# A change to a kernel

A Trainium2 kernel in Tile. Each change is traced through the code before it is run; then its result is given, and at the end why.

## The inputs

From the reference program:

~~~python
D_MODEL = 1024
BATCH = 1
SEQ = 1024
DEPTH = 1
SSM_WIDTH = D_MODEL // 4
SSM_GROUP = 16
SSM_GROUPS = SSM_WIDTH // SSM_GROUP
SSM_STATE = 64
RET_HEAD_DIM = 64
RET_WIDTH = D_MODEL // 4
RET_HEADS = RET_WIDTH // RET_HEAD_DIM
RET_CHUNK = 128
ATT_HEAD_DIM = 64
ATT_WIDTH = D_MODEL // 2
ATT_HEADS = ATT_WIDTH // ATT_HEAD_DIM
DILATED_BRANCHES = ((128, 1), (512, 4), (2048, 16))
ATT_BLOCK = 128
MIX_WIDTH = SSM_WIDTH + RET_WIDTH + ATT_WIDTH
IN_WIDTH = SSM_WIDTH + 4 * RET_WIDTH + 3 * ATT_WIDTH
D_FF = 4 * D_MODEL
DEEPNORM_ALPHA = (2 * DEPTH) ** 0.25
DEEPNORM_BETA = (8 * DEPTH) ** -0.25
LN_EPS = 1e-5
DT_MIN = 1e-3
DT_MAX = 1e-1
kernel_name = "hymba_s5_retnet_longnet_deepnorm"
_first_inputs = setup_inputs
_narrow_inputs = setup_inputs
~~~

The reference program's inputs, by name, type and shape:

~~~text
x: float32 [1, 1024, 1024]
w_in: float32 [1, 1024, 2816]
ssm_lambda_re: float32 [1, 16, 64]
ssm_lambda_im: float32 [1, 16, 64]
ssm_b_re: float32 [1, 16, 64, 16]
ssm_b_im: float32 [1, 16, 64, 16]
ssm_c_re: float32 [1, 16, 16, 64]
ssm_c_im: float32 [1, 16, 16, 64]
ssm_d: float32 [1, 256]
ssm_log_dt: float32 [1, 16]
ssm_w_glu: float32 [1, 256, 256]
ssm_b_glu: float32 [1, 256]
ssm_out_norm: float32 [1, 256]
ret_out_norm: float32 [1, 256]
attn_out_norm: float32 [1, 512]
w_out: float32 [1, 1024, 1024]
ln1_w: float32 [1, 1024]
ln1_b: float32 [1, 1024]
mlp_w1: float32 [1, 1024, 4096]
mlp_w2: float32 [1, 4096, 1024]
ln2_w: float32 [1, 1024]
ln2_b: float32 [1, 1024]
~~~

## The kernel

This version passes the check below. Parts that the changes do not touch are left out, as marked.

~~~python
import math
from contextlib import ExitStack
import numpy as np
import concourse.bass as bass
import concourse.tile as tile
from concourse import mybir
from concourse._compat import with_exitstack
from concourse.masks import make_identity
F32 = mybir.dt.float32
F32R = mybir.dt.float32r
I32 = mybir.dt.int32
AF = mybir.ActivationFunctionType
ALU = mybir.AluOpType
PSUM = bass.MemoryType.PSUM
S = 1024
D = 1024
FF = 4096
NKT = D // 128
EPS = 1e-5
ALPHA = 2.0 ** 0.25
NH = 8
NU = 32
LAG = 2
AHEAD = 2
LN2_HI = 0.693359375
LN2_LO = math.log(2.0) - LN2_HI
LOG2E = 1.0 / math.log(2.0)
MAGIC = 12582912.0
TWO_PI = 2.0 * math.pi
PI_A = 6.28125
PI_B = float(np.float32(0.0019340515136718750))
PI_C = TWO_PI - PI_A - PI_B
GELU_C = math.sqrt(2.0 / math.pi)
RET_LG = [math.log(1.0 - 2.0 ** (-5.0 - h)) for h in range(4)]
def shape_tables():
    qi = np.arange(128)[:, None]
    x = np.arange(S)[None, :]
    d = 896 + qi - x
    mult = ((d <= 128).astype(np.float64) + ((d % 4 == 0) & (d <= 512)) + (d % 16 == 0))
    ok = (d >= 0) & (mult > 0)
    lnc = np.log(np.where(ok, mult, 1.0))
    bias = np.stack([np.where(ok, 2.0 ** -(h + 1.0) * d - lnc, 1e30) for h in range(NH)])
    i = np.arange(128)
    df = i[None, :] - i[:, None]
    dm = np.stack([np.where(df >= 0, np.exp(np.maximum(df, 0) * lg), 0.0) for lg in RET_LG])
    dmat = dm.reshape(2, 2, 128, 128).transpose(2, 1, 0, 3)
    zeta = np.concatenate([np.repeat(np.exp((127.0 - i) * lg)[:, None], 64, 1) for lg in RET_LG], 1)
# ... lines 48 to 52 left out
class Clock:
    def __init__(self):
        self.t = {}
        self.done = {}
        self.psum = {}
        self.wait = {}
        self.dma = 0.0
    @staticmethod
    def span(ap):
        pitch = max(1, ap.ap[0][0])
        lo = ap.offset % pitch if ap.space != bass.MemoryType.DRAM else 0
        hi = lo + sum((n - 1) * abs(st) for st, n in list(ap.ap)[1:]) + 1
        return (ap.tensor.name, lo, hi) if ap.space != bass.MemoryType.DRAM else (ap.tensor.name, 0, 1 << 40)
    def ready(self, aps):
        r = 0.0
        for ap in aps:
            n, lo, hi = self.span(ap)
            for a, b, t in self.done.get(n, ()):
                if a < hi and b > lo:
                    r = max(r, t)
        return r
    def op(self, eng, cost, ins, out, lat=0.12):
        start = max(self.t.get(eng, 0.0), self.ready(ins))
        names = [ap.tensor.name for ap in list(ins) + list(out)]
        for n in names:
            if n in self.wait:
                start = max(start, self.wait.pop(n))
        end = start + cost
        self.t[eng] = end
        self.note(out, end + lat)
        for n in names:
            if n in self.psum:
                self.psum[n][0] = max(self.psum[n][0], end)
        return end
    def note(self, out, end):
        for ap in out:
            n, lo, hi = self.span(ap)
            keep = [d for d in self.done.get(n, ()) if not (lo <= d[0] and d[1] <= hi)]
            self.done[n] = keep + [(lo, hi, end)]
    def bank(self, ap, tag, bufs):
        q = self.psum.setdefault("#" + tag, [])
        cell = [0.0]
        q.append(cell)
        self.psum[ap.tensor.name] = cell
        if len(q) > bufs:
            self.wait[ap.tensor.name] = q.pop(0)[0] + 0.1
class Engine:
    def __init__(self, eng, name, clock):
        self.eng, self.name, self.clock = eng, name, clock
    def cost(self, m, out, ins, kw):
        n = int(np.prod(out.shape[1:]))
        if self.name == "act":
            return 0.2 + 0.00083 * n + (0.28 if kw.get("accum_out") is not None else 0.0)
        if self.name == "pool":
            if kw.get("op") == ALU.pow:
                return 0.13 + 0.15 * n
            return 0.13 + 0.0021 * n
        if m == "reciprocal":
            return 0.1 + 0.0063 * n
        fast = m in ("tensor_copy", "tensor_scalar", "tensor_scalar_mul", "tensor_scalar_add") and ins[0].space != PSUM
        return 0.1 + (0.00052 if fast else 0.00104) * n
    def __getattr__(self, m):
        fn = getattr(self.eng, m)
        def call(*a, **kw):
            r = fn(*a, **kw)
            is_ap = lambda v: hasattr(v, "tensor") and hasattr(v, "offset")
            out = [v for k, v in kw.items() if k in ("out", "accum_out") and is_ap(v)]
            ins = [v for k, v in kw.items() if k not in ("out", "accum_out") and is_ap(v)]
            pos = [v for v in a if is_ap(v)]
            if "out" not in kw:
                out.insert(0, pos.pop(0))
            ins = pos + ins
            c = self.clock
            if m == "dma_start":
                q = c.op(self.name, 0.06 if self.name == "sp" else 1.0, [], [])
                c.dma = max(c.dma, q, c.ready(ins)) + int(np.prod(out[0].shape)) * 4 / 330e3
                c.note(out, c.dma + 2.0)
            else:
                c.op(self.name, self.cost(m, out[0], ins or out, kw), ins, out)
            return r
        return call
class Stream:
    def __init__(self, clock):
        self.clock = clock
        self.flags = set()
        self.parts = []
    def add(self, gen, first=False):
        self.parts.insert(0 if first else len(self.parts), [gen, None])
    def when(self, part):
        w = part[1]
        if isinstance(w, str):
            return 0.0 if w in self.flags else None
        return self.clock.ready(w) if w else 0.0
    def advance(self):
        now = self.clock.t.get("pe", 0.0) + 0.05
        best = None
        for part in self.parts:
            r = self.when(part)
            if r is None:
                continue
            r = max(r, now)
            if best is None or r < best[0] - 1e-9:
                best = (r, part)
        if best is None:
            raise RuntimeError("waiting for %s" % [q[1] for q in self.parts])
        part = best[1]
        try:
            part[1] = next(part[0])
        except StopIteration:
            self.parts.remove(part)
    def until(self, *flags):
        while not all(n in self.flags for n in flags):
            self.advance()
@with_exitstack
def trunk_kernel(ctx: ExitStack, tc: tile.TileContext, t_in, out):
    nc = tc.nc
    clock = Clock()
    pe, act, dve, pool, sp = (Engine(e, n, clock) for e, n in (
        (nc.tensor, "pe"), (nc.scalar, "act"), (nc.vector, "dve"), (nc.gpsimd, "pool"), (nc.sync, "sp")))
    G = lambda n: t_in[n]
    x_d = G("x")[0]
    w_in = G("w_in")[0]
    w_out = G("w_out")[0]
    w1_d = G("mlp_w1")[0]
    w2_d = G("mlp_w2")[0]
    out_d = out[0]
    ctx.enter_context(tc.manual_schedule())
    cst = ctx.enter_context(tc.tile_pool(name="cst", bufs=1))
    bigp = ctx.enter_context(tc.tile_pool(name="bigp", bufs=1))
    up = ctx.enter_context(tc.tile_pool(name="up", bufs=NU))
    hp = ctx.enter_context(tc.tile_pool(name="hp", bufs=4))
    sm = ctx.enter_context(tc.tile_pool(name="sm", bufs=2))
    pp = ctx.enter_context(tc.tile_pool(name="pp", bufs=8, space=PSUM))
    dram = ctx.enter_context(tc.tile_pool(name="dram", bufs=1, space=bass.MemoryType.DRAM))
    mix_d = dram.tile([8, 128, S], F32, name="mix_d")
    st_ = Stream(clock)
    flag = st_.flags.add
    def U(shape, dt=F32, name="u"):
        return up.tile(shape, dt, tag="u", name=name)
    def H(shape, dt=F32, name="h"):
        return hp.tile(shape, dt, tag="h", name=name)
    def PM(shape=(128, 512)):
        t = pp.tile(list(shape), F32, tag="main", bufs=3, name="pm")
        clock.bank(t, "main", 3)
        return t
    def PS(shape=(128, 512), name="ps"):
        t = pp.tile(list(shape), F32, tag="side", bufs=5, name=name)
        clock.bank(t, "side", 5)
        return t
    def f(ap):
        return ap.bitcast(F32)
    def tt(eng, o, a, b, op):
        eng.tensor_tensor(out=o, in0=a, in1=b, op=op)
    def stt(o, a, s, b, op0, op1):
        dve.scalar_tensor_tensor(out=o, in0=a, scalar=s, in1=b, op0=op0, op1=op1)
    def tsc(o, a, s1, s2, op0, op1):
        dve.tensor_scalar(out=o, in0=a, scalar1=s1, scalar2=s2, op0=op0, op1=op1)
    M, A_, SUB = ALU.mult, ALU.add, ALU.subtract
    def mm(ps, a, b, start, stop):
        n = int(np.prod(b.shape[1:]))
        nc.tensor.matmul(ps, a, b, start=start, stop=stop)
        clock.op("pe", max(0.112, n * 0.000415) if a.dtype == F32R else max(0.21, n * 0.00166), [a, b], [ps])
    def tr(ps, a, idn):
        nc.tensor.transpose(ps, a, idn)
        clock.op("pe", 0.108, [a], [ps])
    def mm3(ps, ah, al, bh, bl, first, last):
        mm(ps, ah, bh, first, False)
        mm(ps, ah, bl, False, False)
        mm(ps, al, bh, False, last)
    ident = cst.tile([128, 128], F32, name="ident")
    make_identity(nc, ident)
    ones = cst.tile([128, 128], F32, name="ones")
    pool.memset(ones, 1.0)
    nhalf = cst.tile([128, 1], F32, name="nhalf")
    pool.memset(nhalf, -0.5)
    cols = cst.tile([128, 24], F32, name="cols")
    rss = cols[:, 16:24]
    retw, ssmw, bglu, attw = cols[:, 0:2], cols[:, 2:4], cols[:, 4:6], cols[:, 8:12]
    def w_dma(src, shape):
        raw = U(shape, name="wraw")
        sp.dma_start(out=raw, in_=src)
        return raw
    def w_split(raw, shape, hi=None, lo=None, eng=None, scale=None):
        hi = U(shape, F32R, "whi") if hi is None else hi
        lo = U(shape, F32R, "wlo") if lo is None else lo
        if scale is not None:
            act.activation(hi, raw, AF.Copy, scale=scale)
            stt(lo, raw, scale, f(hi), M, SUB)
        else:
            act.copy(hi, raw)
            tt(eng or pool, lo, raw, f(hi), SUB)
        return hi, lo
    def kp_view(src):
        return src.rearrange("(k p) c -> p k c", p=128)
    def units_chunk(c0):
        return [(kp_view(w_in[a * 512:(a + 1) * 512, c0:c0 + 256]), [128, 4, 256]) for a in range(2)]
    def units_tile(src, c0):
        return [(kp_view(src[:, c0:c0 + 128]), [128, NKT, 128])]
    XA = bigp.tile([128, NKT, S], F32R, tag="A", name="XA")
    XB = bigp.tile([128, NKT, S], F32R, tag="B", name="XB")
    def split_tokens(src, hi, lo):
        for a in range(2):
            ps = PS((128, 4, 128), "ps_x")
            for i in range(4):
                k = 4 * a + i
                tr(ps[:, i], src[:, k * 128:(k + 1) * 128], ident)
            h = hi(a)
            act.copy(h, ps)
            tt(dve, lo(a), ps, f(h), SUB)
    def split_x(t):
        split_tokens(xts[t], lambda a: XA[:, 4 * a:4 * a + 4, t * 128:(t + 1) * 128],
                     lambda a: XB[:, 4 * a:4 * a + 4, t * 128:(t + 1) * 128])
    def tm_groups(hl, evac, pre=None):
        for tp in range(4):
            ps = PM((128, 2, 256))
            for i in range(2):
                t = 2 * tp + i
                tok = slice(t * 128, (t + 1) * 128)
                if pre:
                    yield from pre(t)
                for k in range(NKT):
                    wh, wl = hl[k // 4]
                    yield [XB[:, k, tok], wl]
                    mm3(ps[:, i], XA[:, k, tok], XB[:, k, tok], wh[:, k % 4], wl[:, k % 4], k == 0, k == NKT - 1)
            evac(tp, ps)
    def fm_groups(hl, evac):
        wh, wl = hl[0]
        for th in range(2):
            ps = PM()
            tok = slice(th * 512, (th + 1) * 512)
            for k in range(NKT):
                yield [wl]
                mm3(ps, wh[:, k], wl[:, k], XA[:, k, tok], XB[:, k, tok], k == 0, k == NKT - 1)
            evac(th, ps)
    def u_groups(hl, evac):
        for jp in range(4):
            ps = PM((128, 2, 256))
            for i in range(2):
                j = 2 * jp + i
                for k in range(NKT):
                    wh, wl = hl[k // 4]
                    yield [wl]
                    mm3(ps[:, i], XA[:, k, j::8], XB[:, k, j::8], wh[:, k % 4], wl[:, k % 4], k == 0, k == NKT - 1)
            evac(jp, ps)
    def dense(jobs):
        raws, hls = {}, {}
        def dma(j):
            if j < len(jobs):
                raws[j] = [w_dma(*u) for u in jobs[j][0]]
        def split(j):
            if j < len(jobs):
                hls[j] = [w_split(r, u[1]) for r, u in zip(raws.pop(j), jobs[j][0])]
# ... lines 305 to 318 left out
    T = {}
    def ev_rv(tp, ps):
        if tp == 0:
            T["rv"] = [U([128, 4, 256], name=f"rv{a}") for a in range(2)]
        act.copy(T["rv"][tp // 2][:, 2 * (tp % 2):2 * (tp % 2) + 2], ps)
    def ev_rg(tp, ps):
        if tp == 0:
            T["sg"] = [U([128, 4, 256], name=f"sg{a}") for a in range(2)]
        th = H([128, 2, 256], name="rgth")
        act.activation(th, ps, AF.Tanh, scale=0.5)
        stt(T["sg"][tp // 2][:, 2 * (tp % 2):2 * (tp % 2) + 2], th, 1.0, ps, A_, M)
    def ev_rq(p):
        def g(th, ps):
            if th == 0:
                T["rq", p] = U([128, S], name=f"rq{p}")
                T["rqx", p] = U([128, S], name=f"rqx{p}")
            act.copy(T["rq", p][:, th * 512:(th + 1) * 512], ps)
            tt(dve, T["rqx", p][:, th * 512:(th + 1) * 512].rearrange("p (n q) -> p n q", q=128),
               ps.rearrange("p (n q) -> p n q", q=128),
               xiT[:, p:p + 1, :].to_broadcast([128, 4, 128]), M)
        return g
    def ev_rk(p):
        def g(th, ps):
            if th == 0:
                T["rk", p] = U([128, S], name=f"rk{p}")
            act.mul(T["rk", p][:, th * 512:(th + 1) * 512], ps, 0.125)
        return g
    def ev_u(jp, ps):
        if jp == 0:
            T["u2"] = [U([128, 8, 128], name=f"u2{a}") for a in range(2)]
        for a in range(2):
            act.copy(T["u2"][a].rearrange("p g (j h) -> p j g h", j=8)[:, 2 * jp:2 * jp + 2],
                     ps.rearrange("p j (g h) -> p j g h", g=16)[:, :, 8 * a:8 * a + 8])
    def ev_av(c):
        def g(tp, ps):
            if c == 0:
                if tp == 0:
                    T["V", 0] = [U([128, 2, 4, 2, 64], F32R, "v") for _ in range(4)]
                hi, lo = (T["V", 0][tp][:, :, :, s] for s in range(2))
                pv = ps.rearrange("p t (h d) -> p t h d", h=4)
                act.copy(hi, pv)
                tt(dve, lo, pv, f(hi), SUB)
            else:
                if tp == 0:
                    T["V1"] = [U([128, 4, 256], name="v1") for _ in range(2)]
                act.copy(T["V1"][tp // 2][:, 2 * (tp % 2):2 * (tp % 2) + 2], ps)
        return g
    def ev_qk(p, kind, scale):
        def g(th, ps):
            if th == 0:
                T[kind, p] = U([128, S], name=kind)
            act.mul(T[kind, p][:, th * 512:(th + 1) * 512], ps, scale)
        return g
    xts = []
    def load_x(t):
        xt = U([128, D], name="xt")
        for a in range(2):
            sp.dma_start(out=xt[:, a * 512:(a + 1) * 512], in_=x_d[t * 128:(t + 1) * 128, a * 512:(a + 1) * 512])
        xts.append(xt)
    load_x(0)
    def rv_groups(hl):
        def pre(t):
            for u in ((0, 1) if t == 0 else (t + 1,) if t < 7 else ()):
                yield [xts[u]]
                split_x(u)
                if u + 4 < 8:
                    load_x(u + 4)
        return tm_groups(hl, ev_rv, pre)
# ... lines 387 to 393 left out
    def qk_jobs(p):
        return [(units_tile(w_in, 1280 + 128 * p), lambda hl: fm_groups(hl, ev_qk(p, "aq", -0.125)), None),
                (units_tile(w_in, 1792 + 128 * p), lambda hl: fm_groups(hl, ev_qk(p, "ak", 1.0)), f"qk{p}")]
# ... lines 397 to 407 left out
    sp.dma_start(out=tabs, in_=G("c_tabs"))
    def small_loads():
        dq = pool
        dq.dma_start(out=retw, in_=G("ret_out_norm")[0].rearrange("(k p) -> p k", p=128))
        dq.dma_start(out=ssmw, in_=G("ssm_out_norm")[0].rearrange("(k p) -> p k", p=128))
        dq.dma_start(out=bglu, in_=G("ssm_b_glu")[0].rearrange("(k p) -> p k", p=128))
        dq.dma_start(out=attw, in_=G("attn_out_norm")[0].rearrange("(k p) -> p k", p=128))
    cut = [U([128, S], name="par"), 0]
    def carve(*shape, rows=128):
        n = int(np.prod(shape))
        if cut[1] + n > S:
            cut[:] = [U([128, S], name="par"), 0]
        v = cut[0][:rows, cut[1]:cut[1] + n]
        cut[1] += n
        names = "abcd"[:len(shape)]
        if len(shape) > 1:
            v = v.rearrange(f"p ({' '.join(names)}) -> p {' '.join(names)}", **dict(zip(names, shape)))
        return v
    def ssm_params():
# ... lines 427 to 433 left out
        for dst, src in ((bre, "ssm_b_re"), (bim, "ssm_b_im")):
# ... lines 435 to 437 left out
        for ri, src in enumerate(("ssm_c_re", "ssm_c_im")):
# ... lines 439 to 448 left out
        ps = PS((128, 3, 8), "ps_prm")
# ... lines 450 to 457 left out
        def dexp(o, x):
            tsc(w_r, x, -87.0, 88.0, ALU.max, ALU.min)
            tsc(w_n, w_r, LOG2E, MAGIC, M, A_)
            dve.tensor_scalar_add(w_n, w_n, -MAGIC)
            stt(w_r, w_n, -LN2_HI, w_r, M, A_)
            stt(w_r, w_n, -LN2_LO, w_r, M, A_)
            dve.tensor_scalar_mul(w_q, w_r, 1.0 / 40320)
            for k in (5040.0, 720.0, 120.0, 24.0, 6.0, 2.0, 1.0):
                stt(w_q, w_q, 1.0 / k, w_r, A_, M)
            tsc(w_e, w_n, 127.0, float(1 << 23), A_, M)
            dve.tensor_copy(w_i, w_e)
            stt(o, w_q, 1.0, w_i.bitcast(F32), A_, M)
# ... lines 470 to 493 left out
        for _ in range(2):
# ... lines 495 to 497 left out
        PR, PI = carve(9, 8), carve(9, 8)
# ... lines 499 to 503 left out
        def cpow(orr, oi, ar, ai, br, bi, n):
            a_r, a_i = (v.unsqueeze(1).to_broadcast([128, n, 8]) for v in (ar, ai))
            tt(dve, wp1[:, :n], br, a_r, M)
            tt(dve, wp2[:, :n], bi, a_i, M)
            tt(dve, orr, wp1[:, :n], wp2[:, :n], SUB)
            tt(dve, wp1[:, :n], br, a_i, M)
            tt(dve, wp2[:, :n], bi, a_r, M)
            tt(dve, oi, wp1[:, :n], wp2[:, :n], A_)
# ... lines 512 to 539 left out
        QR, QI = carve(12, 8), carve(12, 8)
# ... lines 541 to 551 left out
        V = [U([128, 8, 8, 16], name=f"V{i}") for i in range(2)]
        vw = U([128, 8, 8, 16], name="vw")
        def cmul(o_r, o_i, pr, pi, br, bi, w, op_r, op_i):
            tt(dve, o_r, pr, br, M)
            tt(dve, w, pi, bi, M)
            tt(dve, o_r, o_r, w, op_r)
            tt(dve, o_i, pr, bi, M)
            tt(dve, w, pi, br, M)
            tt(dve, o_i, o_i, w, op_i)
        def pw(k):
            return (v[:, k].unsqueeze(2).to_broadcast([128, 8, 16]) for v in (PR, PI))
# ... lines 563 to 573 left out
        C = carve(2, 8, 16)
        ps = PS((128, 2, 128), "ps_c")
# ... lines 576 to 587 left out
        for ri, src in enumerate((bbr, bbi)):
# ... lines 589 to 619 left out
    def ssm():
# ... lines 621 to 623 left out
        QR, QI = T.pop("Q")
        UT = [U([128, 8, 128], name=f"UT{a}") for a in range(2)]
# ... lines 626 to 632 left out
        X = [U([128, 8, 16, 8], name=f"X{ri}") for ri in range(2)]
# ... lines 634 to 645 left out
        def cstep(dr, di, sr, si, qr, qi, n):
            q_r, q_i = (v.unsqueeze(2).to_broadcast([128, 8, n]) for v in (qr, qi))
            a, b, c, d = (w[:, :, :n] for w in w4)
            tt(dve, a, sr, q_r, M)
            tt(dve, b, si, q_i, M)
            tt(dve, c, sr, q_i, M)
            tt(dve, d, si, q_r, M)
            tt(dve, a, a, b, SUB)
            tt(dve, c, c, d, A_)
            tt(dve, dr, dr, a, A_)
            tt(dve, di, di, c, A_)
# ... lines 657 to 660 left out
        CR = [carve(8, 16) for ri in range(2)]
# ... lines 662 to 712 left out
        sp.dma_start(out=wg, in_=kp_view(G("ssm_w_glu")[0]))
# ... lines 714 to 742 left out
        ps = PS((128, 8, 64), "ps_rs")
# ... lines 744 to 749 left out
    def retention():
# ... lines 751 to 754 left out
        R = [U([128, 4, 2, 128], name=f"R{a}") for a in range(2)]
# ... lines 756 to 758 left out
        for np_ in range(4):
# ... lines 760 to 809 left out
            mv = sm.tile([128, 2, 4, 2], F32, name="mv")
            for i in range(2):
                for h in range(4):
                    st = sm.tile([128, 6], F32, bufs=4, name="st")
                    dve.bn_stats(st, po[:, i, h * 64:(h + 1) * 64])
                    dve.bn_aggr(mv[:, i, h], st)
            rst = sm.tile([128, 2, 4], F32, name="rst")
# ... lines 817 to 837 left out
        for n in ("rv", "sg", ("rq", 0), ("rq", 1), ("rqx", 0), ("rqx", 1), ("rk", 0), ("rk", 1)):
            T.pop(n)
        flag("ret")
    SQ = cst.tile([128, S], F32, name="SQ")
    def attention():
        stk = {}
        def stack(h):
            p, e = h // 2, h % 2
            b, ob = slice(64 * e, 64 * e + 64), slice(64 - 64 * e, 128 - 64 * e)
            aq, ak = T["aq", p], T["ak", p]
            Qs, KH = U([128, S], F32R, "Qs"), U([128, S], F32R, "KH")
            if e == 0:
                T["KL", p] = U([128, S], F32R, "KL")
            KL = T["KL", p] if e == 0 else T.pop(("KL", p))
            act.copy(Qs[b], aq[b])
            tt(pool, Qs[ob], aq[b], f(Qs[b]), SUB)
            act.copy(KH[b], ak[b])
            dve.tensor_copy(KH[ob], f(KH[b]))
            tt(pool, KL[b], ak[b], f(KH[b]), SUB)
            bias = U([128, S], name="abias")
            sp.dma_start(out=bias, in_=G("c_bias")[h])
            stk[h] = (Qs, KH, KL, bias)
        def scores():
            i_ = 0
            for h in range(NH):
                if h == 0:
                    yield "qk0"
                    stack(0)
                Qs, KH, KL, bias = stk.pop(h)
                b = slice(64 * (h % 2), 64 * (h % 2) + 64)
                for m in range(4):
                    if i_ >= 2:
                        yield f"val{i_ - 2}"
                    Pn = []
                    for i in range(2):
                        qb = 2 * m + i
                        n = (qb + 1) * 128
                        q = slice(qb * 128, (qb + 1) * 128)
                        s = U([128, S], name="s")
                        mn = sm.tile([128, 2], F32, bufs=6, name="mn")
                        for c0 in range(0, n, 512):
                            c1 = min(n, c0 + 512)
                            yield [Qs, KL, KH, bias]
                            ps = PS(name="ps_s")
                            mm(ps[:, :c1 - c0], Qs[:, q], KH[:, c0:c1], True, False)
                            mm(ps[:, :c1 - c0], Qs[b, q], KL[b, c0:c1], False, True)
                            off = (7 - qb) * 128
                            dve.tensor_tensor_reduce(
                                out=s[:, c0:c1], in0=ps[:, :c1 - c0], in1=bias[:, off + c0:off + c1], scale=1.0,
                                scalar=3e38 if c0 == 0 else mn[:, 0:1], op0=ALU.add, op1=ALU.min,
                                accum_out=mn[:, c0 // 512:c0 // 512 + 1])
                        Pn.append((s, mn, n))
                    for s, mn, n in Pn:
                        c = (n - 1) // 512
                        yield [mn]
                        l = sm.tile([128, 2], F32, bufs=6, name="l")
                        act.activation(s[:, :n], s[:, :n], AF.Exp, scale=-1.0, bias=mn[:, c:c + 1], accum_out=l[:, 0:1])
                        yield [l]
                        dve.reciprocal(l[:, 1:2], l[:, 0:1])
                        dve.tensor_scalar_mul(s[:, :n], s[:, :n], l[:, 1:2])
                    T["P", i_] = [v[0] for v in Pn]
                    flag(f"P{i_}")
                    i_ += 1
                    if m == AHEAD and h + 1 < NH:
                        if h % 2:
                            yield f"qk{h // 2 + 1}"
                        stack(h + 1)
        def values():
            pend = []
            def pv():
                pt, po, i_, h, m, kp = pend.pop(0)
                p, e = h // 2, h % 2
                V = T["V", h // 4]
                yield [pt]
                for kb in range(2):
                    q0 = 128 * kb if kp == m else 0
                    v = V[kp][:, kb, h % 4].rearrange("p s d -> p (s d)")
                    mm(po[:, q0:256], v, pt[:, 0, kb, q0:], kp == 0 and kb == 0, False)
                    mm(po[:, q0:256], v, pt[:, 1, kb, q0:], False, kp == m and kb == 1)
                if kp < m:
                    return
                b = slice(64 * e, 64 * e + 64)
                c = slice(m * 256, (m + 1) * 256)
                if m == 0 and e == 0:
                    T["mix"] = U([128, S], name="mixp")
                vl = H([64, 256], name="vl")
                act.copy(vl, po[64:128, :256])
                tt(dve, T["mix"][b, c], po[:64, :256], vl, A_)
                yield [T["mix"][:, c]]
                if h < 2:
                    act.activation(SQ[b, c], T["mix"][b, c], AF.Square)
                else:
                    sqt = H([128, 256], name="sqt")
                    act.activation(sqt[b], T["mix"][b, c], AF.Square)
                    tt(pool, SQ[b, c], SQ[b, c], sqt[b], A_)
                if e == 1 and m == 3:
                    pool.dma_start(out=mix_d[4 + p], in_=T.pop("mix"))
            for i_ in range(4 * NH):
                h, m = i_ // 4, i_ % 4
                if i_ == 16:
                    yield "av1"
                    while pend:
                        yield from pv()
                    T["V", 1] = [U([128, 2, 4, 2, 64], F32R, "v") for _ in range(4)]
                    for a in range(4):
                        hi, lo = (T["V", 1][a][:, :, :, s] for s in range(2))
                        src = T["V1"][a // 2][:, 2 * (a % 2):2 * (a % 2) + 2].rearrange("p t (h d) -> p t h d", h=4)
                        act.copy(hi, src)
                        tt(pool, lo, src, f(hi), SUB)
                    T.pop("V1")
                yield f"P{i_}"
                Pn = T.pop(("P", i_))
                po = None
                for kp in range(m + 1):
                    yield Pn
                    ps = PS((128, 2, 256), "ps_pt")
                    for i in range(2):
                        for kb in range(2):
                            if kp == m and kb > i:
                                continue
                            tr(ps[:, kb, i * 128:(i + 1) * 128],
# ... lines 959 to 970 left out
                    if kp == m:
                        flag(f"val{i_}")
                    if len(pend) >= LAG:
                        yield from pv()
                    pend.append((pt, po, i_, h, m, kp))
            while pend:
                yield from pv()
            flag("att")
        return values(), scores()
    st_.add(retention())
    st_.add(ssm())
    for g in attention():
        st_.add(g)
    st_.add(ssm_params())
    st_.add(main)
    st_.until("ret", "ssm", "qk3")
    def row_bc(name):
        t = U([128, D], name="lnrow")
        sp.dma_start(out=t, in_=G(name)[0:1].to_broadcast([128, D]))
        return t
    def layer_norm(v, w, b_, last=False):
        st = sm.tile([128, 2, 6], F32, name="lnst")
        for a in range(2):
            dve.bn_stats(st[:, a], v[:, a * 512:(a + 1) * 512])
        mv = sm.tile([128, 2], F32, name="lnmv")
        dve.bn_aggr(mv, st)
        r = sm.tile([128, 1], F32, name="lnr")
        dve.tensor_scalar_add(r, mv[:, 1:2], EPS)
        tt(pool, r, r, nhalf, ALU.pow)
        tsc(v, v, mv[:, 0:1], r, SUB, M)
        tt(dve, v, v, w, M)
        tt(dve if last else pool, v, v, b_, A_)
    MB = bigp.tile([128, 8, S], F32R, tag="A", name="MB")
    WB = bigp.tile([128, 8, D], F32R, tag="B", name="WB")
    for t_ in (MB, WB):
        clock.wait[t_.tensor.name] = clock.t["pe"]
    x1 = []
    def out_b():
        for k in range(4):
            raw = w_dma(w_out[k * 128:(k + 1) * 128, :], [128, D])
            w_split(raw, None, WB[:, k], WB[:, 4 + k])
            raw = w_dma(mix_d[k], [128, S])
            w_split(raw, None, MB[:, k], MB[:, 4 + k], dve)
            yield
        for t in range(8):
            tok = slice(t * 128, (t + 1) * 128)
            xr = w_dma(x_d[tok, :], [128, D])
            v = U([128, D], name="x1")
            for dh in range(2):
                c = slice(dh * 512, (dh + 1) * 512)
                for g in range(2):
                    ps = PM()
                    for k in (2 - 2 * g, 3 - 2 * g):
                        yield [MB[:, 4 + k], WB[:, 4 + k]]
                        mm3(ps, MB[:, k, tok], MB[:, 4 + k, tok], WB[:, k, c], WB[:, 4 + k, c], k % 2 == 0, k % 2 == 1)
                    if g == 0:
                        stt(v[:, c], xr[:, c], ALPHA, ps, M, A_)
                    else:
                        stt(v[:, c], ps, rss[:, t:t + 1], v[:, c], M, A_)
            x1.append(v)
        flag("outb")
    st_.add(out_b())
    st_.until("att", "outb")
    wa, ma = [], []
    for k in range(4):
        wa.append(w_split(w_dma(w_out[(4 + k) * 128:(5 + k) * 128, :], [128, D]), [128, D]))
        ma.append(w_split(w_dma(mix_d[4 + k], [128, S]), [128, S], scale=attw[:, k:k + 1]))
    l1w, l1b = row_bc("ln1_w"), row_bc("ln1_b")
    XT = [None, None]
    for t in range(8):
        tok = slice(t * 128, (t + 1) * 128)
        psr = PS(name="ps_r")
        mm(psr[:, 0:2], SQ[:, tok], ones[:, 0:2], True, True)
        rt = sm.tile([128, 1], F32, name="rt")
        tsc(rt, psr[:, 0:1], 1.0 / 512, EPS, M, A_)
        tt(pool, rt, rt, nhalf, ALU.pow)
        v = x1[t]
        for dh in range(2):
            c = slice(dh * 512, (dh + 1) * 512)
            ps = PM()
            for k in range(4):
                mm3(ps, ma[k][0][:, tok], ma[k][1][:, tok], wa[k][0][:, c], wa[k][1][:, c], k == 0, k == 3)
            stt(v[:, c], ps, rt, v[:, c], M, A_)
        layer_norm(v, l1w, l1b)
        if t > 0:
            put_x1(t - 1)
        def put_x1(t):
            if XT[t // 4] is None:
                XT[t // 4] = bigp.tile([128, 2, NKT, 512], F32R, tag="BA"[t // 4], name=f"XT{t // 4}")
            hx, tk = XT[t // 4], slice((t % 4) * 128, (t % 4 + 1) * 128)
            split_tokens(x1[t], lambda a: hx[:, 0, 4 * a:4 * a + 4, tk], lambda a: hx[:, 1, 4 * a:4 * a + 4, tk])
    put_x1(7)
    NG = FF // 256
    raws, hls = {}, {}
    def m_dma(g):
        if g < NG:
            raws[g] = ([w_dma(*units_tile(w1_d, (2 * g + i) * 128)[0]) for i in range(2)] +
                       [w_dma(w2_d[(2 * g + i) * 128:(2 * g + i + 1) * 128, :], [128, D]) for i in range(2)])
    def m_split(g):
        if g < NG:
            r = raws.pop(g)
            hls[g] = ([w_split(v, [128, NKT, 128]) for v in r[:2]], [w_split(v, [128, D]) for v in r[2:]])
    m_dma(0)
    m_split(0)
    l2w, l2b = row_bc("ln2_w"), row_bc("ln2_b")
    hs = {}
    def up_proj(g):
        ws = hls[g][0]
        hs[g] = [[None, None], [None, None]]
        for th in range(2):
            for i in range(2):
                ps = PM()
                wh, wl = ws[i]
                for k in range(NKT):
                    mm3(ps, wh[:, k], wl[:, k], XT[th][:, 0, k], XT[th][:, 1, k], k == 0, k == NKT - 1)
                r = H([128, 512], name="relu")
                act.activation(r, ps, AF.Relu)
                tt(dve, r, r, r, M)
                hh = U([128, 2, 512], F32R, "hh")
                act.copy(hh[:, 0], r)
                tt(pool, hh[:, 1], r, f(hh[:, 0]), SUB)
                hs[g][th][i] = hh
                yield
    def down_proj(g):
        w2s, hg = hls.pop(g)[1], hs.pop(g)
        for t in range(8):
            tk = slice((t % 4) * 128, (t % 4 + 1) * 128)
            for dh in range(2):
                c = slice(dh * 512, (dh + 1) * 512)
                ps = PS(name="ps_2")
                for i in range(2):
                    hh = hg[t // 4][i]
                    mm3(ps, hh[:, 0, tk], hh[:, 1, tk], w2s[i][0][:, c], w2s[i][1][:, c], i == 0, i == 1)
                if g == 0:
                    stt(x1[t][:, c], x1[t][:, c], ALPHA, ps, M, A_)
                else:
                    tt(dve, x1[t][:, c], x1[t][:, c], ps, A_)
            if g == NG - 1:
                layer_norm(x1[t], l2w, l2b, last=True)
                sp.dma_start(out=out_d[t * 128:(t + 1) * 128, :], in_=x1[t])
            if t % 2:
                yield
    for g in range(NG + 1):
        a = up_proj(g) if g < NG else iter(())
        b = down_proj(g - 1) if g else iter(())
        m_dma(g + 1)
        for i in range(4):
            next(a, None)
            if i == 1:
                m_split(g + 1)
            next(b, None)
        for _ in a:
            pass
        for _ in b:
            pass
_INS = ["x", "w_in", "ssm_lambda_re", "ssm_lambda_im", "ssm_b_re", "ssm_b_im", "ssm_c_re", "ssm_c_im",
        "ssm_d", "ssm_log_dt", "ssm_w_glu", "ssm_b_glu", "ssm_out_norm", "ret_out_norm", "attn_out_norm",
        "w_out", "ln1_w", "ln1_b", "mlp_w1", "mlp_w2", "ln2_w", "ln2_b"]
def kernel(**inputs):
    import concourse.bacc as bacc
    from concourse.bass_utils import run_bass_kernel_spmd
    nc = bacc.Bacc("TRN2", target_bir_lowering=False, num_devices=1)
    arrays, t_in = {}, {}
    src = {n: np.ascontiguousarray(inputs[n]) for n in _INS}
    src.update(shape_tables())
    for n, a in src.items():
        arrays["in_" + n] = a
        t_in[n] = nc.dram_tensor("in_" + n, a.shape, mybir.dt.from_np(a.dtype), kind="ExternalInput").ap()
    out = nc.dram_tensor("out_0", (1, S, D), F32, kind="ExternalOutput").ap()
    with tile.TileContext(nc) as tc:
        trunk_kernel(tc, t_in, out)
    r = run_bass_kernel_spmd(nc, [arrays], core_ids=[0])
    return r.results[0]["out_0"]
~~~

## The check

Each version is built for the chip and then run in the instruction-level simulator with its race detector on. The run must end, and the outputs must be finite and agree with the reference within bounds. A version can fail by a data race, a semaphore race, a deadlock, NaN or inf, wrong values, a read of memory that it has not written, or a refusal by the build. The simulator fills memory that was never written with NaN and refuses most reads of bytes that still belong to an earlier tile. Tile gives a tile its slot at its first write; tiles of one tag take their slots in the order in which the code first writes them, while other ready work may be reordered; a deadlock over slots is found when the kernel is built.

## Change 1, to the kernel above

~~~diff
--- before.py
+++ after.py
@@ -21,7 +21,8 @@
 NH = 8
 NU = 32
 LAG = 2
-AHEAD = 2
+SEQ = [(h, m) for h in range(6) for m in range(4)] + [(h, m) for m in range(4) for h in (6, 7)]
+MARGIN = 0.3
 LN2_HI = 0.693359375
 LN2_LO = math.log(2.0) - LN2_HI
 LOG2E = 1.0 / math.log(2.0)
@@ -100,7 +101,7 @@
     def __init__(self, eng, name, clock):
         self.eng, self.name, self.clock = eng, name, clock
     def cost(self, m, out, ins, kw):
-        n = int(np.prod(out.shape[1:]))
+        n = max(int(np.prod(v.shape[1:])) for v in [out] + ins[:1])
         if self.name == "act":
             return 0.2 + 0.00083 * n + (0.28 if kw.get("accum_out") is not None else 0.0)
         if self.name == "pool":
@@ -110,7 +111,7 @@
         if m == "reciprocal":
             return 0.1 + 0.0063 * n
         fast = m in ("tensor_copy", "tensor_scalar", "tensor_scalar_mul", "tensor_scalar_add") and ins[0].space != PSUM
-        return 0.1 + (0.00052 if fast else 0.00104) * n
+        return (0.18 if n < 100 else 0.1) + (0.00052 if fast else 0.00104) * n
     def __getattr__(self, m):
         fn = getattr(self.eng, m)
         def call(*a, **kw):
@@ -142,7 +143,7 @@
         w = part[1]
         if isinstance(w, str):
             return 0.0 if w in self.flags else None
-        return self.clock.ready(w) if w else 0.0
+        return self.clock.ready(w) + MARGIN if w else 0.0
     def advance(self):
         now = self.clock.t.get("pe", 0.0) + 0.05
         best = None
@@ -250,18 +251,17 @@
         return [(kp_view(src[:, c0:c0 + 128]), [128, NKT, 128])]
     XA = bigp.tile([128, NKT, S], F32R, tag="A", name="XA")
     XB = bigp.tile([128, NKT, S], F32R, tag="B", name="XB")
-    def split_tokens(src, hi, lo):
+    def split_half(src, a, hi, lo):
+        ps = PS((128, 4, 128), "ps_x")
+        for i in range(4):
+            k = 4 * a + i
+            tr(ps[:, i], src[:, k * 128:(k + 1) * 128], ident)
+        act.copy(hi, ps)
+        tt(dve, lo, ps, f(hi), SUB)
+    def split_x(t):
+        tok = slice(t * 128, (t + 1) * 128)
         for a in range(2):
-            ps = PS((128, 4, 128), "ps_x")
-            for i in range(4):
-                k = 4 * a + i
-                tr(ps[:, i], src[:, k * 128:(k + 1) * 128], ident)
-            h = hi(a)
-            act.copy(h, ps)
-            tt(dve, lo(a), ps, f(h), SUB)
-    def split_x(t):
-        split_tokens(xts[t], lambda a: XA[:, 4 * a:4 * a + 4, t * 128:(t + 1) * 128],
-                     lambda a: XB[:, 4 * a:4 * a + 4, t * 128:(t + 1) * 128])
+            split_half(xts[t], a, XA[:, 4 * a:4 * a + 4, tok], XB[:, 4 * a:4 * a + 4, tok])
     def tm_groups(hl, evac, pre=None):
         for tp in range(4):
             ps = PM((128, 2, 256))
@@ -858,14 +858,11 @@
             sp.dma_start(out=bias, in_=G("c_bias")[h])
             stk[h] = (Qs, KH, KL, bias)
         def scores():
-            i_ = 0
-            for h in range(NH):
-                if h == 0:
-                    yield "qk0"
-                    stack(0)
-                Qs, KH, KL, bias = stk.pop(h)
-                b = slice(64 * (h % 2), 64 * (h % 2) + 64)
-                for m in range(4):
+            yield "qk0"
+            stack(0)
+            for i_, (h, m) in enumerate(SEQ):
+                    Qs, KH, KL, bias = stk[h]
+                    b = slice(64 * (h % 2), 64 * (h % 2) + 64)
                     if i_ >= 2:
                         yield f"val{i_ - 2}"
                     Pn = []
@@ -897,11 +894,10 @@
                         dve.tensor_scalar_mul(s[:, :n], s[:, :n], l[:, 1:2])
                     T["P", i_] = [v[0] for v in Pn]
                     flag(f"P{i_}")
-                    i_ += 1
-                    if m == AHEAD and h + 1 < NH:
-                        if h % 2:
-                            yield f"qk{h // 2 + 1}"
-                        stack(h + 1)
+                    for j, _ in SEQ[i_ + 1:i_ + 3]:
+                        if j not in stk:
+                            yield f"qk{j // 2}"
+                            stack(j)
         def values():
             pend = []
             def pv():
@@ -930,10 +926,11 @@
                     sqt = H([128, 256], name="sqt")
                     act.activation(sqt[b], T["mix"][b, c], AF.Square)
                     tt(pool, SQ[b, c], SQ[b, c], sqt[b], A_)
-                if e == 1 and m == 3:
-                    pool.dma_start(out=mix_d[4 + p], in_=T.pop("mix"))
-            for i_ in range(4 * NH):
-                h, m = i_ // 4, i_ % 4
+                if e == 1 and p == 3:
+                    flag(f"mix{m}")
+                elif e == 1 and m == 3:
+                    pool.dma_start(out=mix_d[4 + p], in_=T["mix"])
+            for i_, (h, m) in enumerate(SEQ):
                 if i_ == 16:
                     yield "av1"
                     while pend:
@@ -988,6 +985,7 @@
         t = U([128, D], name="lnrow")
         sp.dma_start(out=t, in_=G(name)[0:1].to_broadcast([128, D]))
         return t
+    lnw = {}
     def layer_norm(v, w, b_, last=False):
         st = sm.tile([128, 2, 6], F32, name="lnst")
         for a in range(2):
@@ -997,25 +995,36 @@
         r = sm.tile([128, 1], F32, name="lnr")
         dve.tensor_scalar_add(r, mv[:, 1:2], EPS)
         tt(pool, r, r, nhalf, ALU.pow)
+        yield [r]
         tsc(v, v, mv[:, 0:1], r, SUB, M)
         tt(dve, v, v, w, M)
         tt(dve if last else pool, v, v, b_, A_)
-    MB = bigp.tile([128, 8, S], F32R, tag="A", name="MB")
-    WB = bigp.tile([128, 8, D], F32R, tag="B", name="WB")
-    for t_ in (MB, WB):
-        clock.wait[t_.tensor.name] = clock.t["pe"]
+    def big(tag, shape, name):
+        t = bigp.tile(shape, F32R, tag=tag, name=name)
+        clock.wait[t.tensor.name] = clock.t["pe"] + 0.1
+        return t
     x1 = []
+    wa = {}
     def out_b():
-        for k in range(4):
-            raw = w_dma(w_out[k * 128:(k + 1) * 128, :], [128, D])
-            w_split(raw, None, WB[:, k], WB[:, 4 + k])
-            raw = w_dma(mix_d[k], [128, S])
-            w_split(raw, None, MB[:, k], MB[:, 4 + k], dve)
-            yield
+        MB, WB = big("A", [128, 8, S], "MB"), big("B", [128, 8, D], "WB")
+        raws = {}
+        order = [(s_, k) for k in (2, 3, 0, 1) for s_ in (0, 1)]
+        def get(i):
+            if i < len(order):
+                s_, k = order[i]
+                raws[i] = w_dma(mix_d[k] if s_ else w_out[k * 128:(k + 1) * 128, :], [128, D])
+        get(0)
+        get(1)
+        for i, (s_, k) in enumerate(order):
+            yield [raws[i]]
+            dst = MB if s_ else WB
+            w_split(raws.pop(i), None, dst[:, k], dst[:, 4 + k], dve if s_ else pool)
+            get(i + 2)
+        xr = w_dma(x_d[0:128, :], [128, D])
         for t in range(8):
             tok = slice(t * 128, (t + 1) * 128)
-            xr = w_dma(x_d[tok, :], [128, D])
             v = U([128, D], name="x1")
+            nx = w_dma(x_d[(t + 1) * 128:(t + 2) * 128, :], [128, D]) if t < 7 else None
             for dh in range(2):
                 c = slice(dh * 512, (dh + 1) * 512)
                 for g in range(2):
@@ -1028,40 +1037,70 @@
                     else:
                         stt(v[:, c], ps, rss[:, t:t + 1], v[:, c], M, A_)
             x1.append(v)
+            xr = nx
         flag("outb")
-    st_.add(out_b())
-    st_.until("att", "outb")
-    wa, ma = [], []
-    for k in range(4):
-        wa.append(w_split(w_dma(w_out[(4 + k) * 128:(5 + k) * 128, :], [128, D]), [128, D]))
-        ma.append(w_split(w_dma(mix_d[4 + k], [128, S]), [128, S], scale=attw[:, k:k + 1]))
-    l1w, l1b = row_bc("ln1_w"), row_bc("ln1_b")
+    def out_a_weights():
+        yield "outb"
+        WA = big("A", [128, 8, D], "WA")
+        wa["t"] = WA
+        raw = w_dma(w_out[512:640, :], [128, D])
+        for k in range(4):
+            yield [raw]
+            nx = w_dma(w_out[(5 + k) * 128:(6 + k) * 128, :], [128, D]) if k < 3 else None
+            w_split(raw, None, WA[:, k], WA[:, 4 + k], scale=attw[:, k:k + 1])
+            raw = nx
+        flag("wa")
     XT = [None, None]
-    for t in range(8):
-        tok = slice(t * 128, (t + 1) * 128)
-        psr = PS(name="ps_r")
-        mm(psr[:, 0:2], SQ[:, tok], ones[:, 0:2], True, True)
-        rt = sm.tile([128, 1], F32, name="rt")
-        tsc(rt, psr[:, 0:1], 1.0 / 512, EPS, M, A_)
-        tt(pool, rt, rt, nhalf, ALU.pow)
+    def norm1(t):
         v = x1[t]
-        for dh in range(2):
-            c = slice(dh * 512, (dh + 1) * 512)
-            ps = PM()
-            for k in range(4):
-                mm3(ps, ma[k][0][:, tok], ma[k][1][:, tok], wa[k][0][:, c], wa[k][1][:, c], k == 0, k == 3)
-            stt(v[:, c], ps, rt, v[:, c], M, A_)
-        layer_norm(v, l1w, l1b)
-        if t > 0:
-            put_x1(t - 1)
-        def put_x1(t):
-            if XT[t // 4] is None:
-                XT[t // 4] = bigp.tile([128, 2, NKT, 512], F32R, tag="BA"[t // 4], name=f"XT{t // 4}")
-            hx, tk = XT[t // 4], slice((t % 4) * 128, (t % 4 + 1) * 128)
-            split_tokens(x1[t], lambda a: hx[:, 0, 4 * a:4 * a + 4, tk], lambda a: hx[:, 1, 4 * a:4 * a + 4, tk])
-    put_x1(7)
+        yield from layer_norm(v, lnw["ln1_w"], lnw["ln1_b"])
+        if XT[t // 4] is None:
+            XT[t // 4] = big("BA"[t // 4], [128, 2, NKT, 512], f"XT{t // 4}")
+        hx, tk = XT[t // 4], slice((t % 4) * 128, (t % 4 + 1) * 128)
+        for a in range(2):
+            yield [v]
+            split_half(v, a, hx[:, 0, 4 * a:4 * a + 4, tk], hx[:, 1, 4 * a:4 * a + 4, tk])
+        flag(f"x1T{t}")
+    def out_a():
+        yield "wa"
+        WA = wa["t"]
+        def get(m):
+            r = U([128, 3, 256], name="mraw")
+            sp.dma_start(out=r, in_=mix_d[4:7, :, m * 256:(m + 1) * 256].rearrange("k p c -> p k c"))
+            return r
+        lnw["ln1_w"], lnw["ln1_b"] = row_bc("ln1_w"), row_bc("ln1_b")
+        raw = get(0)
+        for m in range(4):
+            q = slice(m * 256, (m + 1) * 256)
+            hi, lo = U([128, 4, 256], F32R, "mah"), U([128, 4, 256], F32R, "mal")
+            yield [raw]
+            act.copy(hi[:, 0:3], raw)
+            tt(pool, lo[:, 0:3], raw, f(hi[:, 0:3]), SUB)
+            raw = get(m + 1) if m < 3 else None
+            yield f"mix{m}"
+            yield [T["mix"][:, q], SQ[:, q]]
+            act.copy(hi[:, 3], T["mix"][:, q])
+            tt(dve, lo[:, 3], T["mix"][:, q], f(hi[:, 3]), SUB)
+            psr = PS((128, 2, 256), name="ps_r")
+            for i in range(2):
+                mm(psr[:, i, 0:2], SQ[:, (2 * m + i) * 128:(2 * m + i + 1) * 128], ones[:, 0:2], True, True)
+            rt = sm.tile([128, 2], F32, name="rt")
+            tsc(rt, psr[:, :, 0], 1.0 / 512, EPS, M, A_)
+            tt(pool, rt, rt, nhalf.to_broadcast([128, 2]), ALU.pow)
+            for i in range(2):
+                t = 2 * m + i
+                v, tok = x1[t], slice(i * 128, (i + 1) * 128)
+                for dh in range(2):
+                    c = slice(dh * 512, (dh + 1) * 512)
+                    ps = PM()
+                    for k in range(4):
+                        yield [hi[:, k], lo[:, k]]
+                        mm3(ps, hi[:, k, tok], lo[:, k, tok], WA[:, k, c], WA[:, 4 + k, c], k == 0, k == 3)
+                    stt(v[:, c], ps, rt[:, i:i + 1], v[:, c], M, A_)
+                st_.add(norm1(t), True)
+        flag("outa")
     NG = FF // 256
-    raws, hls = {}, {}
+    raws, hls, hs = {}, {}, {}
     def m_dma(g):
         if g < NG:
             raws[g] = ([w_dma(*units_tile(w1_d, (2 * g + i) * 128)[0]) for i in range(2)] +
@@ -1070,59 +1109,66 @@
         if g < NG:
             r = raws.pop(g)
             hls[g] = ([w_split(v, [128, NKT, 128]) for v in r[:2]], [w_split(v, [128, D]) for v in r[2:]])
-    m_dma(0)
-    m_split(0)
-    l2w, l2b = row_bc("ln2_w"), row_bc("ln2_b")
-    hs = {}
-    def up_proj(g):
-        ws = hls[g][0]
-        hs[g] = [[None, None], [None, None]]
-        for th in range(2):
-            for i in range(2):
-                ps = PM()
-                wh, wl = ws[i]
-                for k in range(NKT):
-                    mm3(ps, wh[:, k], wl[:, k], XT[th][:, 0, k], XT[th][:, 1, k], k == 0, k == NKT - 1)
-                r = H([128, 512], name="relu")
-                act.activation(r, ps, AF.Relu)
-                tt(dve, r, r, r, M)
-                hh = U([128, 2, 512], F32R, "hh")
-                act.copy(hh[:, 0], r)
-                tt(pool, hh[:, 1], r, f(hh[:, 0]), SUB)
-                hs[g][th][i] = hh
-                yield
-    def down_proj(g):
-        w2s, hg = hls.pop(g)[1], hs.pop(g)
+    def up_proj(g, th):
+        for i in range(2):
+            ps = PM()
+            wh, wl = hls[g][0][i]
+            for k in range(NKT):
+                yield [wl]
+                mm3(ps, wh[:, k], wl[:, k], XT[th][:, 0, k], XT[th][:, 1, k], k == 0, k == NKT - 1)
+            r = H([128, 512], name="relu")
+            act.activation(r, ps, AF.Relu)
+            tt(dve, r, r, r, M)
+            hh = U([128, 2, 512], F32R, "hh")
+            act.copy(hh[:, 0], r)
+            tt(pool, hh[:, 1], r, f(hh[:, 0]), SUB)
+            hs[g, th, i] = hh
+    def norm2(t):
+        yield from layer_norm(x1[t], lnw["ln2_w"], lnw["ln2_b"], last=t == 7)
+        sp.dma_start(out=out_d[t * 128:(t + 1) * 128, :], in_=x1[t])
+    def down_proj(gs, t):
+        tk = slice((t % 4) * 128, (t % 4 + 1) * 128)
+        fs = [(hs[g, t // 4, i], hls[g][1][i]) for g in gs for i in range(2)]
+        for dh in range(2):
+            c = slice(dh * 512, (dh + 1) * 512)
+            ps = PS(name="ps_2")
+            for j, (hh, (wh, wl)) in enumerate(fs):
+                yield [hh, wl]
+                mm3(ps, hh[:, 0, tk], hh[:, 1, tk], wh[:, c], wl[:, c], j == 0, j == len(fs) - 1)
+            if gs[0] == 0:
+                stt(x1[t][:, c], x1[t][:, c], ALPHA, ps, M, A_)
+            else:
+                tt(dve, x1[t][:, c], x1[t][:, c], ps, A_)
+        if gs[-1] == NG - 1:
+            st_.add(norm2(t), True)
+    def mlp():
+        yield "wa"
+        m_dma(0)
+        m_split(0)
+        m_dma(1)
+        yield "x1T3"
+        yield from up_proj(0, 0)
+        m_split(1)
+        yield "x1T7"
+        yield from up_proj(0, 1)
+        for g in range(NG - 2):
+            m_dma(g + 2)
+            steps = [up_proj(g + 1, 0), up_proj(g + 1, 1)]
+            for t in range(8):
+                if t % 4 == 0:
+                    yield from steps[t // 4]
+                if t == 4:
+                    m_split(g + 2)
+                yield from down_proj([g], t)
+        lnw["ln2_w"], lnw["ln2_b"] = row_bc("ln2_w"), row_bc("ln2_b")
+        yield from up_proj(NG - 1, 0)
+        yield from up_proj(NG - 1, 1)
         for t in range(8):
-            tk = slice((t % 4) * 128, (t % 4 + 1) * 128)
-            for dh in range(2):
-                c = slice(dh * 512, (dh + 1) * 512)
-                ps = PS(name="ps_2")
-                for i in range(2):
-                    hh = hg[t // 4][i]
-                    mm3(ps, hh[:, 0, tk], hh[:, 1, tk], w2s[i][0][:, c], w2s[i][1][:, c], i == 0, i == 1)
-                if g == 0:
-                    stt(x1[t][:, c], x1[t][:, c], ALPHA, ps, M, A_)
-                else:
-                    tt(dve, x1[t][:, c], x1[t][:, c], ps, A_)
-            if g == NG - 1:
-                layer_norm(x1[t], l2w, l2b, last=True)
-                sp.dma_start(out=out_d[t * 128:(t + 1) * 128, :], in_=x1[t])
-            if t % 2:
-                yield
-    for g in range(NG + 1):
-        a = up_proj(g) if g < NG else iter(())
-        b = down_proj(g - 1) if g else iter(())
-        m_dma(g + 1)
-        for i in range(4):
-            next(a, None)
-            if i == 1:
-                m_split(g + 1)
-            next(b, None)
-        for _ in a:
-            pass
-        for _ in b:
-            pass
+            yield from down_proj([NG - 2, NG - 1], t)
+    for part in (out_a_weights(), out_b(), out_a(), mlp()):
+        st_.add(part)
+    while st_.parts:
+        st_.advance()
 _INS = ["x", "w_in", "ssm_lambda_re", "ssm_lambda_im", "ssm_b_re", "ssm_b_im", "ssm_c_re", "ssm_c_im",
         "ssm_d", "ssm_log_dt", "ssm_w_glu", "ssm_b_glu", "ssm_out_norm", "ret_out_norm", "attn_out_norm",
         "w_out", "ln1_w", "ln1_b", "mlp_w1", "mlp_w2", "ln2_w", "ln2_b"]
~~~

### Trace

**1. The diff by hunk.**
- Constants: `AHEAD` gives way to `SEQ`, which runs heads 0..5 in order and then interleaves heads 6 and 7 by `m`. `MARGIN` is new.
- `Engine.cost` and `Stream.when`: estimated times change, and so does trace order.
- `split_tokens` becomes `split_half`, with one "side" PSUM tile per half.
- `scores` and `values` walk `SEQ`. `stk` is no longer popped. Head pair 3 stays in `T["mix"]`, signalled by flags `mix0..mix3`.
- `layer_norm` becomes a generator with `yield [r]`.
- `big` allocates in `bigp` tags A and B, which have `bufs=1`. MB and WB move inside `out_b`, with loads one step ahead.
- New `out_a_weights`: WA, 8x1024 F32R, tag A, after flag `outb`.
- New `norm1`, `out_a`: XT[0] in tag B, XT[1] in tag A. `mraw`, `mah`, `mal` come from tag "u".
- `up_proj`, `down_proj`, `norm2` and `mlp` become stream parts. The last two groups share one PSUM accumulation. `until("att", "outb")` is gone.

**2. Does SEQ stack each head before use?** At `i_`=2 the slice `SEQ[3:5]` is (0,3),(1,0), so head 1 is stacked. At `i_`=22 it is (5,3),(6,0), giving head 6. At `i_`=23 it is (6,0),(7,0), giving head 7. `KL` is stored at head 6 and popped at head 7. At `i_`=31 the slice is empty. Entry 16 is (4,0), where `V[1]` is built, as before. The indices hold.

**3. Who writes T["mix"] for pair 3?** `m == 0 and e == 0` allocates at (6,0), before (7,0). Heads 6 and 7 write both partition halves of columns `m*256..` before `flag(f"mix{m}")`, which sits in `pv` under `e == 1 and p == 3`. In `out_a`, `yield f"mix{m}"` stands before the read. SQ is updated earlier in the same `pv`. These bytes are written before the read is traced.

**4. New operands.** `nhalf.to_broadcast([128, 2])` goes to Pool with SBUF operands only. `psr[:, :, 0]` is a PSUM input of VectorE, which is legal. `mm(psr[:, i, 0:2])` uses start=True for i=0 and then i=1 in one bank. The second clears written-bits only, not data, as the Trainium skill's PSUM page states, and nothing accumulates afterwards. `mraw` is 3*256*4 = 3072 bytes against a 4096-byte slot. `mah` and `mal` are exactly 4096 bytes.

**5. Does the paired down projection accumulate properly?** For gs=[14,15], `fs` has 4 entries, `j == 0` starts and `j == 3` stops. The loop over g in 0..13 handles groups 0..13 and projects g+1 up to 14. `up_proj(15, ...)` follows, then groups 14 and 15 are added. Every group is added once. `gs[0] == 0` applies ALPHA once.

**6. Is the mix_d read ordered after its write?** `get(0)` in `out_a` reads `mix_d[4:7]` after waiting only for `"wa"`. Slice 6 is written by `pool.dma_start` at (5,3). The old `until("att", "outb")` supplied this order; now only the modelled clock does. `until(..., "qk3")` says that the keys of pair 3 exist, not that head 5 has finished. The exact progress of attention depends partly on the omitted `dense` and `values` lines. This stays an open possibility: a read traced before the write would see unwritten DRAM.

**7. Tag B.** WB is last read in `out_b` at t=7, before `flag("outb")`. XT[0] is created in `norm1(0)`, added from `out_a` after `"wa"`, which follows `outb`. All readers of WB are earlier in the program on PE. XT[0] gets its slot.

**8. Tag A.** MB's readers end at `outb`, and WA is allocated after it. XT[1] is then allocated by `"BA"[t // 4]` at t=4, hence in the same single slot of A. Are all reads of WA traced before XT[1] is first written? WA is read by `mm3(ps, hi..., WA[:, k, c], WA[:, 4 + k, c], ...)` for t=0..7. The part `norm1(4)` is added straight after t=4, through `st_.add(norm1(t), True)`, at the front of the list. Its waits are `[r]` and `[v]`; neither mentions `outa` or t=7.

**9. Timing by the file's own clock.** One `mm` with n=512 costs 0.212 us, so one t takes 24 of them, about 5.1 us of PE. t=5, 6 and 7 are about 15 us, plus the m=3 operands. `norm1(4)` needs two `bn_stats` (about 0.63 each), `bn_aggr`, an add and the Pool pow: near 3 us. Then come 0.63 and 1.16 on DVE and 2.28 on Pool, so `[v]` is ready near 8 us, margins included. On a tie `advance` picks the front part, and that is `norm1(4)`. A backlog on DVE delays both, since `out_a` gets only three "main" banks and needs DVE to empty them. Waiting for `mix3` would push t=6 and t=7 later still. So XT[1]'s first write is traced around t=6, with WA reads for t=7 still to come.

**10. What the machine does.** Under `manual_schedule` each engine keeps the traced order. `act.copy(hi, ps)` into XT[1] needs slot A, free only after WA's last reader, the t=7 matmul. Can PE get there alone? Behind the blocked copy, DVE's `tt(dve, lo, ps, f(hi), SUB)` waits for ACT. Behind that stand the `stt` evacuations of the "main" banks. t=6 and t=7 need four banks and there are three, so PE stalls for an evacuation that sits behind the blocked DVE instruction. If the write comes before m=3 is set up, `act.copy(hi[:, 3], ...)` is stuck behind it too. ACT waits for PE, PE for DVE, DVE for ACT: a cycle over slot A.

**11. Could an earlier order avoid it?** If the write fell after the t=7 matmuls there would be no cycle, but no line demands that. The previous version kept its attention weights in "u" tiles, so tag A held only MB, finished at `outb`, when XT[1] came.

**12. Tag "u" pressure.** `mlp` starts on `"wa"` alone: 4 raws and 8 split tiles of group 0, then 4 raws of group 1. With 8 x1 tiles that is up to 24. Added to these are `T["mix"]`, two norm rows, `mraw`, `mah`, `mal` and whatever attention still holds: 4 V, four Q/K tiles, KL, two biases and P tiles. That can exceed 32, since `att` gates none of it. An ACT write of a weight split could then wait for attention work placed behind it on ACT. This is a second way into the same kind of cycle.

**13. Weighing.** The tag A cycle follows from printed lines and would be met while building, ahead of any simulated value. The mix_d order in step 6 is only possible, and would show later. The forecast is a deadlock over slots, with XT[1] waiting for WA.

Verdict before the run: it deadlocks (chance of passing: 12 in 100).

### Result

The version deadlocked.

~~~text
DeadlockException: Deadlock detected!
Tile wlo_4960 (needed by I-4962, InstTensorTensor from kernel.py::118) is waiting for a slot of tag 'u' of pool 'up' (bufs=32); all of that tag's slots are held by KH_4859, KL_4860, Qs_4858, abias_4866, ak_3982, aq_3760, lnrow_4939, lnrow_4941, mah_4945, mal_4946, mixp_4402, mraw_4949, pt_4910, s_4868, s_4878, v_4290, v_4291, v_4292, v_4293, whi_4959, wraw_4951, wraw_4953, wraw_4955, wraw_4957, x1_4133, x1_4214, x1_4334, x1_4423, x1_4506, x1_4595, x1_4692, x1_4801.
If the tiles on a line above must be live at the same time, raise bufs= for their tag or give some of them another tag.
  line 1186, in kernel: with tile.TileContext(nc) as tc:
~~~

## Trying a fix

Step 12 found it: `whi_4959` and four `wraw` from `mlp`'s `"wa"` gate fill tag 'u', so `wlo_4960` waits. `mixp_4402`, older than `KL_4860`, is pair 2's, confirming step 6's early `mix_d` read. `"outa"`, `"mix0"` supply both orders; step 9's tag A needs `"outa"` too.

~~~diff
--- before.py
+++ after.py
@@ -1055,4 +1055,6 @@
         v = x1[t]
         yield from layer_norm(v, lnw["ln1_w"], lnw["ln1_b"])
+        if t >= 4:
+            yield "outa"
         if XT[t // 4] is None:
             XT[t // 4] = big("BA"[t // 4], [128, 2, NKT, 512], f"XT{t // 4}")
@@ -1064,4 +1066,5 @@
     def out_a():
         yield "wa"
+        yield "mix0"
         WA = wa["t"]
         def get(m):
@@ -1143,5 +1146,5 @@
             st_.add(norm2(t), True)
     def mlp():
-        yield "wa"
+        yield "outa"
         m_dma(0)
         m_split(0)
~~~

After `mix0`, pair 2's store is traced and head 7 is stacked. Attention then needs up to 19 'u' slots, likely counting the left-out `pt` lines; eight x1, two rows and three `mraw`/`mah`/`mal` tiles make 32, exactly enough. The MLP peaks near 31. XT[1] follows WA's last read. The main risks are a further 'u' tile in left-out lines, or three norms sharing two `sm` slots. Chance of passing: 77 in 100.

The patched version passed the check.

The run confirms that the three waits together let the build finish and the outputs agree; it tests none alone, and the patched version was not run on a chip. The patch cures the fault but adds more order than needed: `"outa"` gives up overlap of group 0's weight loads and first up-projection with `out_a`, and `"mix0"` delays the `mix_d` loads, which need only pair 2's store, and the norm row loads, which do not need even that. The forecast's slot total leaned on left-out lines.

## Why change 1 failed

The rule is the message's: a tile waits until a slot of its tag is free. With each engine kept in traced order, it must not wait for work placed behind it. Before the change, `until("att", "outb")` stood before the attention weights and the MLP loads, so attention had released its tiles. It also put every pair's store ahead of the reads of `mix_d`.

On a chip. The build stops while the instructions are being ordered, so no program exists and nothing reaches a chip.

The trace in hindsight. The outcome was reached mainly by a cause that the message does not report. Step 12 held the reported one, "`mlp` starts on `"wa"` alone", but called it "a second way".

Step 13 is false in "with XT[1] waiting for WA": the waiting tile is a `wlo` of tag `u`. Step 12 put the blocked weight split on ACT; the reported instruction is the `wlo` subtraction, which `m_split` leaves on Pool.

The tag A cycle of steps 8 to 10 is neither confirmed nor refuted. The patched version closes it with `yield "outa"` for `t >= 4`, but no run tested that line alone.

The message bears out step 6's doubt, though no run reached the read: `mixp_4402` and the score tiles `s_4868` and `s_4878`, numbered after head 6's stack and so head 5's last, are still held beside `mraw_4949`, and no tile of head 7's stack is listed. So the load was traced before pair 2's store. The patched version orders them with `yield "mix0"`.

Steps 6 and 12 leaned partly on left-out lines.

To carry over. When a phase barrier such as `until("att", "outb")` is replaced by per-part flags, add up the tiles of the shared tag that every concurrently released part can hold. Then check that no blocked first write stands ahead, on its engine or in the tag's order of first writes, of the work that frees them or of anything that this work waits for.
